# A change to a kernel

A Trainium2 kernel in raw Bass. Each change is traced through the code before it is run; then its result is given, and at the end why.

## The inputs

From the reference program:

~~~python
D_MODEL = 1024
BATCH = 1
SEQ = 512
DEPTH = 2
HEAD_DIM = 64
PLE_DIM = 256
GRID_W = 64
ROPE_THETA = 10000.0
RMS_EPS = 1e-6
D_FF = 2816
A_HEADS = 12
A_KV_HEADS = 4
A_GROUP = A_HEADS // A_KV_HEADS
A_RADIUS = 128
B_PAIRS = ((128, 1), (512, 4), (2048, 16))
B_SLOTS = 4
B_HEADS = B_SLOTS * len(B_PAIRS)
C_HEADS = D_MODEL // HEAD_DIM
NA_KH = 8
NA_KW = 16
A_Q = A_HEADS * HEAD_DIM
A_KV = A_KV_HEADS * HEAD_DIM
B_W = B_HEADS * HEAD_DIM
AB_IN = A_Q + 2 * A_KV + 3 * B_W
AB_OUT = A_Q + B_SLOTS * HEAD_DIM
C_IN = 3 * C_HEADS * HEAD_DIM
C_OUT = C_HEADS * HEAD_DIM
N_EVEN = (DEPTH + 1) // 2
N_ODD = DEPTH // 2
NEG_INF = -1e30
DEPTH_2 = 1
EPS = 1e-6
D_MIX = D_MODEL
HG_HEADS = 4
HG_DK = 128
HG_DV = 128
HG_WIDTH = HG_HEADS * HG_DV
HG_CHUNK = 64
NSA_HEADS = 8
NSA_KV_GROUPS = 2
NSA_HD = 64
NSA_WIDTH = NSA_HEADS * NSA_HD
NSA_KV = NSA_KV_GROUPS * NSA_HD
CMP_BLOCK = 32
CMP_STRIDE = 16
CMP_HIDDEN = 256
SEL_BLOCK = 64
N_SEL = 16
WINDOW = 512
Q_BLOCK = 128
TOP_K = 8
def setup_inputs(seed=0):
    out = dict(first_inputs(seed))
    for name, value in second_inputs(seed + 1).items():
        if name != "x":
            out[name + "_2"] = value
    return out
def setup_inputs(seed=0):
    import zlib
    import numpy as np
    out = dict(_drawn_inputs(seed))
    spreads = {}
    factors = {'sink_a': 56.32,
     'norm1_g_2': 2.969,
     'hg_norm_g_2': 16.467,
     'cmp_pos_k_2': 8.0,
     'cmp_b1_k_2': 60.97,
     'cmp_pos_v_2': 14.085,
     'cmp_b1_v_2': 64.0,
     'final_g_2': 7.93,
     'norm2_g_2': 4.7,
     'router_bias_2': 3.366}
    for name, (base, spread) in spreads.items():
        noise = np.random.default_rng([zlib.crc32(name.encode()), seed]).standard_normal(out[name].shape)
        drawn = base * np.exp(spread * noise) if base else spread * noise
        out[name] = __import__('jax').numpy.asarray(drawn.astype(out[name].dtype))
    for name, factor in factors.items():
        out[name] = (out[name] * factor).astype(out[name].dtype)
    return out
~~~

## The kernel

This version passes the check below. Parts that the changes do not touch are left out, as marked.

~~~python
from contextlib import ExitStack, contextmanager
import numpy as np
import concourse.bass as bass
from concourse import mybir
ALU = mybir.AluOpType
ACT = mybir.ActivationFunctionType
AX = mybir.AxisListType
F32 = mybir.dt.float32
F32R = mybir.dt.float32r
I32 = mybir.dt.int32
P = 128
T = 512
TT = T // P
D = 1024
KD = D // P
# ... lines 16 to 24 left out
TOP_K = 8
MAX_BLOCKS = T * TOP_K // P + N_EXP
MIN_BLOCKS = T * TOP_K // P
# ... lines 28 to 79 left out
        self.eng, self.sem, self.n, self.turn = eng, sem, 0, None
# ... lines 81 to 96 left out
def block_kernel(nc, dr, out, stop_at=None):
    with ExitStack() as ctx:
        def sb(name, n):
            return ctx.enter_context(nc.sbuf_tensor(name, [P, n], F32))
        def sem(name):
            return ctx.enter_context(nc.semaphore(name))
# ... lines 103 to 131 left out
        ps_t = ctx.enter_context(nc.psum_tensor("ps", [P, 8 * T], F32))
# ... lines 133 to 139 left out
        ps = tiles(ps_t[:, :], T)
# ... lines 141 to 209 left out
        def plan_ab():
            q, kk = tiles(big[:, 0:12 * T], T), tiles(big[:, 12 * T:20 * T], T)
            v = tiles(big[:, 20 * T:20 * T + 4 * D], D)
            units = []
            rows = [slice(64 * hf, 64 * hf + 64) for hf in range(2)]
            for p in range(6):
                for t in range(TT):
                    lo, hi = max(t - 1, 0), min(t + 2, TT)
                    n, a, b = (hi - lo) * P, (lo - t + 1) * P, 2 * (len(units) % 2)
                    units.append(dict(
                        mms=[(b + hf, 0, n, q[rows[hf], p, t * P:t * P + P], kk[rows[hf], p // 3, lo * P:hi * P])
# ... lines 221 to 226 left out
            for p in range(2):
                for t in range(TT):
                    tk = slice(t * P, t * P + P)
                    c0 = [[256 + (4 * g + 2 * p + hf) * HD for g in range(3)] for hf in range(2)]
                    units.append(dict(
                        mms=[(hf, 0, T, q[rows[hf], 6 + p, tk], kk[rows[hf], 2 + p, :]) for hf in range(2)]
                        + [(2 + hf, 0, P, q[rows[hf], 8 + p, tk], kk[rows[hf], 4 + p, tk]) for hf in range(2)]
                        + [(2 + hf, P, P, q[rows[hf], 10 + p, tk], kk[rows[hf], 6 + p, tk]) for hf in range(2)],
# ... lines 235 to 242 left out
        def plan_c():
            q, kk = tiles(big[:, 0:8 * T], T), tiles(big[:, 8 * T:16 * T], T)
            v = tiles(big[:, 16 * T:16 * T + 8 * D], D)
            units = []
            for p in range(8):
                for t in range(TT):
                    lo, b = C_LO[t], 2 * (len(units) % 2)
                    slot = len(units) // 2 % 3
                    units.append(dict(
                        mms=[(b + hf, 0, 256, q[64 * hf:64 * hf + 64, p, t * P:t * P + P], kk[64 * hf:64 * hf + 64, p, lo:lo + 256])
                             for hf in range(2)],
                        masks=[[(b + hf, 0, 256, mask[:, D * slot + T * (t % 2) + 256 * hf:D * slot + T * (t % 2) + 256 * hf + 256], 0)]
# ... lines 255 to 271 left out
        def plan_n():
# ... lines 273 to 275 left out
            rows = [slice(64 * hf, 64 * hf + 64) for hf in range(2)]
            units = []
            for p in range(4):
                for t in range(TT):
                    n, tk = (t + 1) * P, slice(t * P, t * P + P)
                    units.append(dict(
                        mms=[(2 * g + hf, n, qr[rows[hf], p, tk], kk[rows[hf], g, 0:n]) for g in range(2) for hf in range(2)],
# ... lines 283 to 285 left out
                        cmp=[(hf, q[rows[hf], p, tk], kcmp[rows[hf], :], (p * TT + t) * 32) for hf in range(2)]))
# ... lines 287 to 327 left out
        s_part = [xn_buf[:, 0:1536], xn_buf[:, 1536:3072], s_buf[:, 0:1536]]
        pt_part = [pt_buf[:, 0:1536], s_buf[:, 1536:3072]]
        v_shifted = sem("v_shifted")
        def scores_of(name, j, hf):
            a = 768 * hf if name == "ab" else 768 * hf + 256 * (j // 3 % 2)
            return s_part[j % 3][:, a:a + (768 if name == "ab" else 256)]
        def turned_of(name, j):
            return pt_part[j % 2] if name == "ab" else pt_part[j % 2][:, T * (j // 2 % 2):T * (j // 2 % 2) + T]
        S_SLOTS, PT_SLOTS = {"ab": 3, "c": 6}, {"ab": 2, "c": 4}
        negm_p, den_p, rden_p = ([small[:, a + 8 * j:a + 8 * j + 8] for j in range(2)] for a in (128, 144, 168))
        es_p, nsink = small[:, 160:168], small[:, 184:196]
        r_sb = acc[:, :]
        c_bias_in = [sem(f"c_bias_in{s}") for s in range(3)]
        p_in, p_upper, p_step = sem("p_in"), sem("p_upper"), sem("p_step")
        hg = {n: sem(f"hg_{n}") for n in ("mask_in", "sig", "ln", "diff", "e", "ql", "kl", "qk", "mul", "pv",
                                          "ex", "kx", "x_ps", "x_sb", "o_sq", "o_sum", "o_std", "o_out", "lbe")}
        cm = {n: sem(f"cm_{n}") for n in ("blk", "step")}
        rt = {n: sem(f"rt_{n}") for n in ("lg_sig",)}
        moe = {n: sem(f"moe_{n}") for n in ("sil_hid", "dn", "sh")}
        tab = {n: sem(f"tab_{n}") for n in (
            "const_in",
            "xt_ps", "xt_sb",
            "diag",
            "tok_ps", "tok_sb", "tok_out",
            "sel_rank",
            "pairs",
            "filled",
            "in",
            "scaled",
            "blocks", "ready")}
        gathered = [sem(f"gathered{s}") for s in range(2)]
        raw_in = [[sem(f"raw_in{s}{j}") for j in range(3)] for s in range(2)]
        raw_upper = [sem(f"raw_upper{j}") for j in range(3)]
        raw_parted = [sem(f"raw_parted{j}") for j in range(3)]
        bk = {n: sem(f"bk_{n}") for n in (
            "staged", "asked",
            "tx", "xh", "xt",
            "gua", "gu",
            "sil", "hid",
            "ht", "hth", "hts",
            "dn",
            "oev")}
        o_out = [sem(f"o_out{s}") for s in range(2)]
        ROWS, EARLY = 16, 4
        row_in = [sem(f"row_in{r}") for r in range(EARLY)]
        row_last = [sem(f"row_last{t}") for t in range(TT)]
        fin = {n: sem(f"fin_{n}") for n in ("row", "mm", "sum", "std", "y")}
        RAW = 2048
        raw = [[big[:, 12288:14336], big[:, 14336:16384], s_buf[:, 0:RAW]],
               [h_buf[:, 0:RAW], h_buf[:, RAW:2 * RAW], s_buf[:, RAW:2 * RAW]]]
        raw_hi = [hid_buf[:, 2 * j * RAW:(2 * j + 1) * RAW] for j in range(3)]
        raw_lo = [hid_buf[:, (2 * j + 1) * RAW:(2 * j + 2) * RAW] for j in range(3)]
        xg = [sq_buf[:, :], tmp_buf[:, :]]
        xgt_hi, xgt_lo = ([tiles(b[:, s * D:(s + 1) * D], P) for s in range(2)] for b in (w_hi_buf, w_lo_buf))
        o_sb = [stage_buf[:, s * D:(s + 1) * D] for s in range(2)]
        ht_at = 16384 + NS * SCMAX
        hid_t_hi, hid_t_lo = ([tiles(hid_buf[:, ht_at + (2 * j + s) * EXP_H:ht_at + (2 * j + s + 1) * EXP_H], P)
                               for s in range(2)] for j in range(2))
        tok = big[:, 12288:16384].rearrange("p (t n) -> p t n", n=D)
        x_tok, sh_tok = (b[:, :].rearrange("p (t n) -> p t n", n=D) for b in (mixed_buf, xn_buf))
        diag = tiles(pt_buf[:, 0:2 * D], P)
        g2_row, fin_row = rot[:, 0:D], [std[:, :], rstd[:, :]]
        rows = ([big[:, 12288 + r * D:12288 + (r + 1) * D] for r in range(4)] +
                [h_buf[:, r * D:(r + 1) * D] for r in range(4)] + [big[:, r * D:(r + 1) * D] for r in range(4, 12)])
        last_hi, last_lo = raw_hi[0], raw_lo[0]
        LATE = [(0, 4), (0, 5), (0, 6), (1, 4), (1, 5), (1, 6), (0, 7), (1, 7)] + [(t, k) for t in (2, 3) for k in range(4, 8)]
        late_row = {tk: rows[i] for i, tk in enumerate(LATE)}
        sil_b, hid_b = ([sil_buf[:, (2 * j + s) * EXP_H:(2 * j + s + 1) * EXP_H] for s in range(2)] for j in range(2))
        slot_r, slot_b, slot_w = (pt_buf[:, 1920 + 32 * j:1952 + 32 * j] for j in range(3))
        slot_f, slot_i = small[:, 0:32], small[:, 32:64].bitcast(I32)
        ssq, sdev, sinv = small[:, 64:68], small[:, 68:72], small[:, 72:76]
        before, iota_t = mask[:, 0:P], mask[:, P:P + T]
        iota_e2 = mask[:, 640:704]
        slot_no, tok_no = mask[:, 704:705], mask[:, 705:709]
        BLOCKS, NO_ROW = MAX_BLOCKS + 4, 4096
        tab_f, FAR = mask[:, 1024:1024 + BLOCKS], 16384
# ... lines 404 to 410 stand in the diff
        def u(phase):
            return BASE[phase][0]
        hg_b = [rstd[:, :]] + [xn_buf[:, (4 + hd) * T:(5 + hd) * T] for hd in range(1, 4)]
        hg_e = [tmp[:, 0, :], tmp[:, 1, :], s_buf[:, 5 * T:6 * T], s_buf[:, 6 * T:7 * T]]
        hg_kl, hg_ql = ([s_buf[:, (j + s) * T:(j + s + 1) * T] for s in range(2)] for j in (0, 2))
        cm_blk = [[mask[:, 1792 + l * 62:1792 + (l + 1) * 62] for l in range(16)],
                  [(acc if l < 8 else sq_buf)[:, (l // 8) * T + l % 8 * 62:(l // 8) * T + (l % 8 + 1) * 62] for l in range(16)]]
        cm_tok, cm_x, cm_t = mask[0:62, 1792:1792 + T], pt_buf[:, 5 * T:5 * T + 248], acc[:, 0:248]
        hg_masked = [tiles(b[:, 4 * T:5 * T], P) for b in (s_buf, pt_buf)]
        X_PAIRS = [(a, b) for a in range(TT) for b in range(a + 1, TT)]
        STAGES = ["ffn1_0", "mix_0", "ffn2_0", "ple_0", "ffn1_1", "mix_1", "ffn2_1", "ple_1", "mix_2", "moe"]
        if stop_at is not None:
            STAGES = STAGES[:STAGES.index(stop_at) + 1]
        ORDER = [ph for st in STAGES for ph in STAGE_PHASES[st]]
        def each_unit(eng, phase, part, work=None, lead=None, beside=0, hook=None):
            n = BASE[phase][1]
            step = 6 if phase.startswith("down") else 2
            then = ORDER[ORDER.index(phase) + 1:][:1]
            ahead = bool(then) and then[0] not in WHOLE
            def floats(j):
                return DOWN[j % 3] * P if phase.startswith("down") else UNIT
            def turn(i, last):
                for j in range(step):
                    if lead is not None and isinstance(i, int) and j == 1:
                        lead()
                    if not last or j + 2 < step:
                        part(phase, i, step, j + 2, floats((j + 2) % step))
                    if work is not None:
                        work(i, j)
            turns = n // step if ahead else n // step - 1
            if beside:
                with eng.Fori(0, beside) as i:
                    turn(i, False)
                work = None
                for i in range(beside, turns):
                    turn(i, False)
            elif hook is not None:
                for i in range(turns):
                    turn(i, False)
                    if i == 0:
                        hook()
            elif lead is not None:
# ... lines 453 to 463 left out
        def _(sp):
# ... lines 465 to 513 left out
            for st in STAGES:
# ... lines 515 to 531 left out
                elif st == "mix_1":
                    def bias(n):
                        sp.dma_start(mask[:, n % 3 * D:(n % 3 + 1) * D], dr["rpb"][n, :, :]).then_inc(c_bias_in[n % 3], 16)
# ... lines 535 to 543 left out
                    vs = tiles(big[:, 16 * T:16 * T + 8 * D], D)
# ... lines 545 to 617 left out
            if stop_at is None:
                for t in range(TT):
                    sp.wait_ge(fin["y"], t + 1)
                    sp.dma_start(out[t * P:(t + 1) * P, :], x_tok[:, t, :]).then_inc(out_done, 16)
# ... lines 622 to 627 left out
        def _(pe):
# ... lines 629 to 1066 left out
            def fill_table():
                for t in range(TT):
                    pe.wait_ge(tab["pairs"], t + 1)
                    pe.wait_ge(tab["scaled"], t + 1)
                    for k in range(TOP_K):
                        last = nc.tensor.matmul(ps[:, 6, 0:BLOCKS], at_r[t][:, k, :], at_b[t][:, k, :],
                                                start=(t == 0 and k == 0), stop=(t == TT - 1 and k == TOP_K - 1))
# ... lines 1074 to 1091 left out
            def turn_tokens(s, n, landed):
# ... lines 1093 to 1095 left out
                for k in range(KD):
                    last = nc.tensor.transpose(ps[:, k // 4, (k % 4) * P:(k % 4) * P + P], xg[s][:, k * P:k * P + P], eye[:, :])
# ... lines 1098 to 1107 left out
                    last.then_inc(bk["gua" if j == 0 else "gu"], 1)
            def turn_hidden(s, n):
                pe.wait_ge(bk["hid"], n + 1)
                for j in range(2):
                    last = nc.tensor.transpose(ps[:, 3, j * P:j * P + P], hid_b[s][:, j * P:j * P + P], eye[:, :])
                last.then_inc(bk["ht"], 1)
            def routed():
                pe.wait_ge(tab["ready"], 1)
                more_n = pe.value_load(n_more[0:1, 0:1], min_val=MIN_BLOCKS // 2 - 2, max_val=MAX_BLOCKS // 2 - 2)
                pe.sem_inc(bk["dn"], 1)
                pe.sem_inc(bk["oev"], 2)
                shared_between(range(4))
                turn_tokens(0, None, 16)
                shared_between(range(4, 6))
                turn_tokens(1, 1, 16)
                shared_between(range(6, KD))
                gate_up(0, 0)
                pe.wait_ge(moe["sh"], KD)
                turn_hidden(0, 0)
                def down(s, i, last=False):
                    pe.wait_ge(bk["hts"], i * 2 + (s + 1))
                    pe.wait_ge(raw_parted[2], i * 2 + (s + 1))
                    pe.wait_ge(bk["oev"], i * 2 + (s + 1))
                    wh, wl = (tiles(last_hi, D), tiles(last_lo, D)) if last else (tiles(raw_hi[2], D), tiles(raw_lo[2], D))
                    for n in range(2):
                        for j in range(2):
                            c = slice(n * T, (n + 1) * T)
                            done = three(ps[:, 4 + 2 * s + n, :], hid_t_hi[s][:, j, :], hid_t_lo[s][:, j, :],
                                         wh[:, j, c], wl[:, j, c], j == 0, j == 1)
                    done.then_inc(bk["dn"], 1)
                with pe.Fori(0, more_n + 1) as i:
                    for s in range(2):
                        turn_tokens(s, i * 2 + (s + 2), i * 16 + 32)
                        gate_up(1 - s, i * 2 + (s + 1))
                        down(s, i)
                        turn_hidden(1 - s, i * 2 + (s + 1))
                gate_up(1, more_n * 2 + 3)
                down(0, more_n + 1)
                turn_hidden(1, more_n * 2 + 3)
                down(1, more_n + 1, last=True)
                pe.wait_ge(bk["oev"], more_n * 2 + 6)
            def sum_rows():
# ... lines 1150 to 1160 stand in the diff
                    s = j % 2
                    pe.wait_ge(loaded[s], 16 * ((U + j) // 2 + 1))
                    w = tiles(stage[s], P)
                    for k in range(KD):
                        last = nc.tensor.matmul(ps[:, j, :], w[:, k, :], xn[:, k, :], start=(k == 0), stop=(k == KD - 1))
                    last.then_inc(units_done, 1)
            for st in STAGES:
                if st.startswith("ffn"):
                    ffn(st)
                elif st.startswith("ple"):
                    l = st[-1]
                    dense(f"pg_{l}", st)
                    pe.wait_ge(p_step, int(l) * 7 + 1)
                    U = u(f"pp_{l}")
                    pe.wait_ge(evac_done, U + 2)
                    for s in range(2):
                        pe.wait_ge(parted, CUT[f"pp_{l}"] + s + 1)
                        wh, wl = tiles(w_hi[s], T), tiles(w_lo[s], T)
                        for m in range(4):
                            for k in range(2):
                                c, t = slice(m * P, m * P + P), slice(k * T, k * T + T)
                                last = three(ps[:, 4 * s + m, :], wh[:, k, c], wl[:, k, c], p_hi[:, t], p_lo[:, t],
                                             k == 0, k == 1)
                            last.then_inc(units_done if m == 3 else p_step, 1)
                elif st == "mix_0":
                    pe.wait_ge(consts_in, 48)
                    dense("in_ab", st)
                    spread_rstd(st)
                    token_major("v_ab")
                    folded("ab")
                    dense("out_ab", "out_ab")
                elif st == "mix_1":
                    dense("in_c", st)
                    spread_rstd(st)
                    token_major("v_c")
                    folded("c")
                    dense("out_c", "out_c")
                elif st == "mix_2":
                    pe.wait_ge(evac_done, u("in_2") + 1)
                    norm_sum("norm1")
                    spread_factor("norm1")
                    dense("in_2", "norm1")
# ... lines 1203 to 1225 left out
        def _(act):
# ... lines 1227 to 1273 left out
            def norm(name, part=True, shift=None):
# ... lines 1275 to 1281 left out
                nc.scalar.activation(o, a, ACT.Sqrt, bias=eps_2 if name == "norm1" else eps[:, 0:1], scale=1.0 / D).then_inc(std_ready, 1)
# ... lines 1283 to 1357 left out
            def gated():
                units = n_units
                def evacuate(k, o):
                    act.wait_ge(att["pt_ready"], k + 1)
                    nc.scalar.activation(o, ps[:, 4 + k % 2, :], ACT.Copy).then_inc(att["pts"], 1)
                for i in range(len(units) + 2):
                    if i >= 2:
# ... lines 1365 to 1367 left out
                        for m, k in enumerate(units[j]["pieces"]):
                            evacuate(k, n_pt[j % 2][:, m * T:m * T + T])
                        if j == C_AT:
                            for hf in range(2):
                                evacuate(c_pieces[hf], c_pt[:, T * hf:T * hf + T])
# ... lines 1373 to 1436 left out
            for st in STAGES:
# ... lines 1438 to 1501 left out
                elif st == "moe":
                    def h_tokens(t):
                        act.wait_ge(tab["xt_ps"], t + 1)
                        b = 2 + 2 * (t % 2)
                        nc.scalar.activation(x_tok[:, t, :], ps_t[:, b * T:b * T + D], ACT.Copy).then_inc(tab["xt_sb"], 1)
# ... lines 1507 to 1517 left out
                    nc.scalar.activation(g2_row, ps_t[:, 0:D], ACT.Copy).then_inc(tab["tok_sb"], 1)
# ... lines 1519 to 1524 left out
                    for t in range(TT):
                        act.wait_ge(tab["tok_ps"], 2 + t + 1)
                        nc.scalar.activation(tok[:, t, :], ps_t[:, 2 * (t % 2) * T:2 * (t % 2) * T + D], ACT.Copy
# ... lines 1528 to 1536 left out
                    def shared_out(m):
                        act.wait_ge(moe["dn"], m + 1)
                        j, t = m // TT, m % TT
                        nc.scalar.activation(sh_tok[:, t, j * T:(j + 1) * T], ps[:, 4 + m % 4, :], ACT.Copy).then_inc(moe["sh"], 1)
# ... lines 1541 to 1545 left out
                    def tokens(s, n):
                        act.wait_ge(bk["tx"], n)
                        nc.scalar.activation(xgt_hi[s], tiles(ps_t[:, 0:D], P), ACT.Copy).then_inc(bk["xh"], 1)
                    def silu(s, n):
                        act.wait_ge(bk["gu"], n)
                        nc.scalar.activation(sil_b[s], ps[:, 2, 0:EXP_H], ACT.Silu).then_inc(bk["sil"], 1)
                    for m in range(KD):
                        shared_out(m)
                        if m == 1:
                            raw_part(0, 0, 16)
                        elif m == 3:
                            tokens(0, 1)
                            raw_part(0, 1, 16)
                        elif m == 5:
                            tokens(1, 2)
                    act.wait_ge(tab["blocks"], 1)
                    more_n = act.value_load(n_more[0:1, 0:1], min_val=MIN_BLOCKS // 2 - 2, max_val=MAX_BLOCKS // 2 - 2)
                    for s in range(2):
                        act.sem_inc(o_out[s], 16)
                    raw_part(1, 0, 16, (bk["gua"], 1))
                    silu(0, 1)
                    raw_part(1, 1, 16, (bk["gu"], 1))
                    def hidden_high(s, i):
                        act.wait_ge(bk["ht"], i * 2 + (s + 1))
                        nc.scalar.activation(hid_t_hi[s], tiles(ps[:, 3, 0:EXP_H], P), ACT.Copy).then_inc(bk["hth"], 1)
                    def evacuate(s, i):
                        act.wait_ge(bk["dn"], i * 2 + (s + 2))
                        act.wait_ge(o_out[s], i * 16 + 16)
                        b = 4 + 2 * s
                        nc.scalar.activation(o_sb[s], ps_t[:, b * T:b * T + D], ACT.Copy).then_inc(bk["oev"], 1)
                    with act.Fori(0, more_n + 1) as i:
                        for s in range(2):
                            hidden_high(s, i)
                            tokens(s, i * 2 + (s + 3))
                            raw_part(s, 2, i * 16 + 16, (bk["dn"], i * 2 + (s + 1)))
                            raw_part(s, 0, i * 16 + 32, (bk["gua"], i * 2 + (s + 2)))
                            silu(1 - s, i * 2 + (s + 2))
                            raw_part(s, 1, i * 16 + 32, (bk["gu"], i * 2 + (s + 2)))
                            evacuate(s, i)
                    hidden_high(0, more_n + 1)
                    raw_part(0, 2, more_n * 16 + 32, (bk["dn"], more_n * 2 + 3))
                    act.wait_ge(raw_in[1][2], more_n * 16 + 32)
                    act.wait_ge(bk["gua"], more_n * 2 + 4)
                    nc.scalar.activation(last_hi, raw[1][2], ACT.Copy).then_inc(raw_upper[2], 1)
# ... lines 1590 to 1601 stand in the diff
                        nc.scalar.activation(sdev[:, t:t + 1], ssq[:, t:t + 1], ACT.Sqrt, bias=eps[:, 0:1], scale=1.0 / D
                                             ).then_inc(fin["std"], 1)
        @block.gpsimd
        def _(pool):
            link = Chain(pool, pool_own)
            link(nc.gpsimd.memset(ones[:, :], 1.0))
            link(nc.gpsimd.memset(eps_2, EPS * EPS))
            nc.gpsimd.memset(eps[:, :], EPS).then_inc(set_up, 1)
            def lower(phase, turn, step, j, n=UNIT):
                s = j % 2
                pool.wait_ge(upper_done, turn * step + (CUT[phase] + j + 1))
                nc.gpsimd.tensor_tensor(w_lo[s][:, 0:n], stage[s][:, 0:n], w_hi[s][:, 0:n].bitcast(F32), ALU.subtract
                                        ).then_inc(parted, 1)
            def weights(phase):
                each_unit(pool, phase, lower)
            def hgrn():
                q, kk = tiles(big[:, R_HQ:R_HF], T), tiles(big[:, R_HF:R_HG], T)
                for i in range(28):
                    hd, lv = i // 7, i % 7
                    n = 8 * hd + lv
                    pool.wait_ge(hg["e"], i + 1)
                    if n >= 2:
                        pool.wait_ge(hg["qk"], n - 1)
                    half = 64 >> lv
                    o, a, b = (x.rearrange("p (n c) -> p n c", c=2 * half)[:, :, 0:half] for x in (hg_kl[n % 2], kk[:, hd, :], hg_e[i % 4]))
                    nc.gpsimd.tensor_tensor(o, a, b, ALU.mult).then_inc(hg["kl"], 1)
            for j in range(2):
                lower(ORDER[0], 0, 2, j)
            for st in STAGES:
                if st == "mix_1":
                    weights("in_c")
                    weights("v_c")
                    weights("out_c")
                elif st == "mix_2":
                    weights("in_2")
                    weights("tok_2")
                    hgrn()
                    for j in range(2):
                        lower("out_2", 0, 2, j)
                    weights("out_2")
                elif st != "moe":
                    if st == "mix_0":
# ... lines 1644 to 1646 left out
                else:
# ... lines 1648 to 1652 left out
                    for s in range(2):
                        link(nc.gpsimd.memset(xg[s], 0.0))
                    pool.wait_ge(tab["in"], 2)
                    more_n = pool.value_load(n_more[0:1, 0:1], min_val=MIN_BLOCKS // 2 - 2, max_val=MAX_BLOCKS // 2 - 2)
                    pool.wait_ge(tab["tok_out"], 16)
                    def gather(s, b, n):
                        nc.gpsimd.tensor_copy(idx[:, s:s + 1], tab_f[:, b]).then_inc(bk["staged"], 1)
                        pool.wait_ge(bk["staged"], n)
                        pool.sem_inc(bk["asked"], 1)
                        nc.gpsimd.indirect_dma_start(
                            out=xg[s], out_offset=None, in_=dr["tok"],
                            in_offset=bass.IndirectOffsetOnAxis(ap=idx[:, s:s + 1], axis=0),
                            bounds_check=T - 1, oob_is_err=False).then_inc(gathered[s], 16)
                    for s in range(2):
                        gather(s, slice(s, s + 1), s + 1)
                    pool.wait_ge(bk["tx"], 1)
                    gather(0, slice(2, 3), 3)
                    with pool.Fori(0, more_n) as i:
                        for s in range(2):
                            pool.wait_ge(bk["tx"], i * 2 + (s + 2))
                            gather(1 - s, bass.ds(i * 2 + (s + 3), 1), i * 2 + (s + 4))
                    pool.wait_ge(bk["tx"], more_n * 2 + 2)
                    gather(1, bass.ds(more_n * 2 + 3, 1), more_n * 2 + 4)
                    def fetch(row, t, k, done):
                        pool.sem_inc(bk["asked"], 1)
                        n = t * TOP_K + k
                        nc.gpsimd.indirect_dma_start(
                            out=row.bitcast(I32), out_offset=None, in_=dr["slots"].rearrange("b p n -> (b p) n"),
                            in_offset=bass.IndirectOffsetOnAxis(ap=slot_i[:, n:n + 1], axis=0)).then_inc(done, 16)
                    for s in range(2):
                        pool.wait_ge(o_out[s], more_n * 16)
                    for k in range(EARLY):
                        if k == 2:
                            pool.wait_ge(o_out[0], more_n * 16 + 16)
                            pool.wait_ge(bk["gu"], more_n * 2 + 4)
                        elif k == 3:
                            pool.wait_ge(o_out[1], more_n * 16 + 16)
                            pool.wait_ge(bk["dn"], more_n * 2 + 4)
                        for t in range(TT):
                            if k < 2 and t % 2 == 0:
                                pool.wait_ge(raw_parted[t // 2], more_n * 2 + (3 + k))
                            fetch(rows[k * TT + t], t, k, row_in[k])
                    for i, (t, k) in enumerate(LATE):
                        if i == 0:
                            for s in range(2):
                                pool.wait_ge(o_out[s], more_n * 16 + 32)
                            pool.wait_ge(o_out[0], more_n * 16 + 48)
                        if k == 7 and t == 0:
                            pool.wait_ge(o_out[1], more_n * 16 + 48)
                        pool.wait_ge(fin["row"], max(i, k == 4 and 4 * t) + 1)
                        fetch(rows[i], t, k, row_last[t] if k == 7 else row_in[t])
        @block.vector
        def _(dve):
            link = Chain(dve, dve_own)
            dve.wait_ge(cols_in, 16)
            dve.wait_ge(set_up, 1)
            dve.sem_inc(evac_done, 2)
            dve.sem_inc(ada["used"], 8)
            def clear_squares():
                link(nc.vector.memset(acc[:, :], 0.0))
            def add_square(hm):
                link(nc.vector.tensor_tensor(sq[:, 0, :], hm, hm, ALU.mult))
                link(nc.vector.tensor_tensor(acc[:, :], acc[:, :], sq[:, 0, :], ALU.add))
            def inverse(name):
                dve.wait_ge(std_ready, NORM_N[name] + 1)
                nc.vector.reciprocal(inv_first if name == "first" else inv_tok, std_tok).then_inc(factor, 1)
            def norm(name, dst):
                gain = col(f"g_{name}")
                inverse(name)
                dve.wait_ge(factor, FACTOR_AT[name] + 2)
                for k in range(KD):
                    ins = nc.vector.scalar_tensor_tensor(out=dst[:, k, :], in0=h[:, k, :], scalar=gain[:, k:k + 1], in1=ps[:, SUM_BANK[name], :],
                                                         op0=ALU.mult, op1=ALU.mult)
                    ins.then_inc(xn_ready, 1)
            def raw_operand(name, m):
                if isinstance(m, int):
                    o, hi, a, g = x_lo[:, m, :], x_hi[:, m, :], h[:, m, :], col(f"g_{name}")[:, m:m + 1]
                else:
                    o, hi, a = (b[:, bass.ds(m * T, T)] for b in (x_lo_buf, x_hi_buf, h_buf))
                    g = col(f"g_{name}")[:, bass.ds(m, 1)]
                hi = hi.bitcast(F32)
                if name == "mix_1":
                    o, hi, a = o.rearrange("p (c r) -> p c r", r=8), hi.rearrange("p (c r) -> p c r", r=8), by_column(a)
                nc.vector.scalar_tensor_tensor(out=o, in0=a, scalar=g, in1=hi, op0=ALU.mult, op1=ALU.subtract).then_inc(x_ready, 1)
            def spread_scale(name):
                dve.wait_ge(factor, FACTOR_AT[name] + 2)
                return nc.vector.tensor_copy(rstd[:, :], ps[:, SUM_BANK[name], :])
            def scale(name):
                if name in BY_TOKEN:
                    inverse(name)
                    link(spread_scale(name))
                    return
                dve.wait_ge(std_ready, NORM_N[name] + 1)
                o, a = rstd[:, :], std[:, :]
                if name == "mix_1":
                    o, a = o.rearrange("p (c r) -> p c r", r=8), by_column(a)
# ... lines 1749 to 2118 left out
            def hgrn():
# ... lines 2120 to 2144 left out
                for n in range(33):
# ... lines 2146 to 2162 left out
                    if lv == 4:
# ... lines 2164 to 2166 left out
                        nc.vector.tensor_copy(xn_buf[:, 0:6 * P], ps_t[:, 2 * T:2 * T + 6 * P]).then_inc(hg["x_sb"], 1)
# ... lines 2168 to 2225 left out
            def tables():
                wr, sel = tiles(s_buf[:, 1024:1280], N_EXP), tiles(s_buf[:, 2560:2816], N_EXP)
                far, nth = tiles(s_buf[:, 2816:3072], N_EXP), tiles(s_buf[:, 3072:3328], N_EXP)
                terms = tiles(pt_buf[:, 0:TOP_K * N_EXP], N_EXP)
# ... lines 2230 to 2251 left out
                for t in range(TT):
                    ins = nc.vector.max(m8[:, t * TOP_K:(t + 1) * TOP_K], far[:, t, :])
# ... lines 2254 to 2260 left out
                for t in range(TT):
                    c = slice(t * TOP_K, (t + 1) * TOP_K)
                    nc.vector.tensor_tensor(at_r[t], iota_t[:, None, 0:P].to_broadcast([P, TOP_K, P]),
                                            slot_r[:, c, None].to_broadcast([P, TOP_K, P]), ALU.is_equal)
                    nc.vector.tensor_tensor(at_b[t], iota_t[:, None, 0:BLOCKS].to_broadcast([P, TOP_K, BLOCKS]),
                                            slot_b[:, c, None].to_broadcast([P, TOP_K, BLOCKS]), ALU.is_equal
# ... lines 2267 to 2273 left out
                for t in range(TT):
                    for k in range(TOP_K):
                        n = t * TOP_K + k
                        ins = nc.vector.scalar_tensor_tensor(
                            out=terms[:, k, :], in0=nth[:, t, :], scalar=float(k + 1), in1=wr[:, t, :],
                            op0=ALU.is_equal, op1=ALU.mult, accum_out=slot_w[:, n:n + 1])
# ... lines 2280 to 2288 left out
            def routed():
# ... lines 2290 to 2294 left out
                    dve.wait_ge(bk["sil"], n)
                    nc.vector.tensor_tensor(hid_b[s], sil_b[s], ps[:, 2, EXP_H:2 * EXP_H], ALU.mult).then_inc(bk["hid"], 1)
                def tokens(s, n):
                    dve.wait_ge(bk["xh"], n)
                    nc.vector.tensor_tensor(xgt_lo[s], tiles(ps_t[:, 0:D], P), xgt_hi[s].bitcast(F32), ALU.subtract
                                            ).then_inc(bk["xt"], 1)
                dve.wait_ge(tab["in"], 2)
                dve.sem_inc(tab["ready"], 1)
                more_n = dve.value_load(n_more[0:1, 0:1], min_val=MIN_BLOCKS // 2 - 2, max_val=MAX_BLOCKS // 2 - 2)
                raw_part(0, 0, 1)
                tokens(0, 1)
                raw_part(0, 1, 1)
                tokens(1, 2)
                hidden(0, 1)
                raw_part(1, 0, 2)
                raw_part(1, 1, 2)
                def hidden_low(s, i):
                    dve.wait_ge(bk["hth"], i * 2 + (s + 1))
                    nc.vector.tensor_tensor(hid_t_lo[s], tiles(ps[:, 3, 0:EXP_H], P), hid_t_hi[s].bitcast(F32),
                                            ALU.subtract).then_inc(bk["hts"], 1)
                with dve.Fori(0, more_n + 1) as i:
                    for s in range(2):
                        hidden_low(s, i)
                        tokens(s, i * 2 + (s + 3))
                        raw_part(s, 2, i * 2 + (s + 1))
                        hidden(1 - s, i * 2 + (s + 2))
                        raw_part(s, 0, i * 2 + (s + 3))
                        raw_part(s, 1, i * 2 + (s + 3))
                hidden_low(0, more_n + 1)
                raw_part(0, 2, more_n * 2 + 3)
                dve.wait_ge(raw_upper[2], more_n * 2 + 4)
                nc.vector.tensor_tensor(last_lo, raw[1][2], last_hi.bitcast(F32), ALU.subtract).then_inc(raw_parted[2], 1)
                hidden(1, more_n * 2 + 4)
                hidden_low(1, more_n + 1)
            def add_row(n):
                k, t = n // TT, n % TT
                if t == 0:
                    dve.wait_ge(row_in[k], 64)
                if k >= 1:
                    dve.wait_ge(fin["row"], n - TT + 1)
                w = slot_w[:, t * TOP_K + k:t * TOP_K + k + 1]
                nc.vector.scalar_tensor_tensor(out=sh_tok[:, t, :], in0=rows[n], scalar=w, in1=sh_tok[:, t, :],
                                               op0=ALU.mult, op1=ALU.add).then_inc(fin["row"], 1)
# ... lines 2338 to 2352 stand in the diff
                    link(nc.vector.reciprocal(sinv[:, t:t + 1], sdev[:, t:t + 1]))
                    for n in range(2):
                        c = slice(n * T, (n + 1) * T)
# ... lines 2356 to 2361 stand in the diff
                        final_norm(t - 1)
                final_norm(TT - 1)
            for st in STAGES:
                if st.startswith("ffn"):
                    ffn(st)
                elif st.startswith("ple"):
                    l = st[-1]
                    scale(st)
                    g = tiles(big[:, 0:8 * T], T)
                    U = u(f"pg_{l}")
                    for m in range(KD):
                        dve.wait_ge(units_done, U + m + 1)
                        if m >= 2:
                            dve.wait_ge(gate_ready, KD * GATED[st] + m - 1)
                        nc.vector.tensor_tensor(tmp[:, m % 2, :], ps[:, m % 2, :], rstd[:, :], ALU.mult).then_inc(evac_done, 1)
                        if m == 2 and st in ADA_SUMS:
                            modulation(st)
                        if m == 3:
                            dve.wait_ge(p_upper, int(l) + 1)
                            nc.vector.tensor_tensor(p_lo, p_buf, p_hi.bitcast(F32), ALU.subtract).then_inc(p_step, 1)
                    U = u(f"pp_{l}")
                    dve.wait_ge(gate_ready, KD * GATED[st] + KD)
                    for s in range(2):
                        for m in range(4):
                            k = 4 * s + m
                            if m == 3:
                                dve.wait_ge(units_done, U + s + 1)
                            else:
                                dve.wait_ge(p_step, int(l) * 7 + 3 * s + m + 2)
                            link(nc.vector.tensor_tensor(g[:, k, :], g[:, k, :], ps[:, k, :], ALU.mult))
                            nc.vector.tensor_tensor(h[:, k, :], h[:, k, :], g[:, k, :], ALU.add).then_inc(h_ready, 1)
                        dve.wait_ge(h_ready, H_AT[st] - KD + 4 * s + 4)
                        dve.sem_inc(evac_done, 1)
                    if l == "0" and stop_at != st:
                        for k in range(KD):
                            dve.wait_ge(x_hi_ready, PART_AT["ffn1_1"] + k + 1)
                            raw_operand("ffn1_1", k)
                elif st == "mix_0":
                    dve.wait_ge(consts_in, 48)
                    scale(st)
                    nc.vector.tensor_tensor(cos_r, cos, rstd[:, :], ALU.mult)
                    link(nc.vector.tensor_tensor(sin_r, sin, rstd[:, :], ALU.mult))
# ... lines 2404 to 2409 left out
                    token_units("v_ab", 0, 3, 20 * T, D)
# ... lines 2411 to 2414 left out
                elif st == "mix_1":
# ... lines 2416 to 2420 left out
                    token_units("v_c", 0, 2, 16 * T, 2 * D)
# ... lines 2422 to 2528 left out
def _lay_out(i):
# ... lines 2530 to 2535 left out
    for l in range(2):
        for k, n in enumerate(("ffn1", "ffn2")):
            g, up = f(f"{n}_w_gate")[l], f(f"{n}_w_up")[l]
            both = np.concatenate([g.reshape(D, NF, 1, P), up.reshape(D, NF, 1, P)], axis=2).reshape(D, 2 * FF)
# ... lines 2540 to 2558 left out
    a["rpb"] = np.stack(bias, axis=1).reshape(8, 2, 2, 2, P, 256).transpose(0, 2, 4, 3, 1, 5).reshape(16, P, D)
# ... lines 2560 to 2573 left out
    a["exp_dn"] = dn.reshape(N_EXP, 2, P, D).transpose(0, 2, 1, 3).reshape(N_EXP, P, -1)
# ... lines 2575 to 2590 left out
def _program(nc, arrays, stop_at=None):
    dr = {n: nc.dram_tensor(f"in_{n}", a.shape, F32, kind="ExternalInput").ap() for n, a in arrays.items()}
    dr["tok"] = nc.dram_tensor("tokens", [T, D], F32, kind="Internal").ap()
    dr["slots"] = nc.dram_tensor("slot_rows", [MAX_BLOCKS, P, D], I32, kind="Internal").ap()
    out = nc.dram_tensor("out_0", [T, D], F32, kind="ExternalOutput").ap()
    block_kernel(nc, dr, out, stop_at)
def kernel(**inputs):
# ... lines 2598 to 2603 left out
    return np.ascontiguousarray(r.results[0]["out_0"]).reshape(1, T, D)
~~~

## The check

Each version is built for the chip and then run in the instruction-level simulator with its race detector on. The run must end, and the outputs must be finite and agree with the reference within bounds. A version can fail by a data race, a semaphore race, a deadlock, NaN or inf, wrong values, a read of memory that it has not written, or a refusal by the build. The simulator fills memory that was never written with NaN and refuses most reads of bytes that still belong to an earlier tile.

## Change 1, to the kernel above

~~~diff
--- before.py
+++ after.py
@@ -404,7 +404,7 @@
         at_r = [tiles(big[:, 8192 + t * TOP_K * P:8192 + (t + 1) * TOP_K * P], P) for t in range(TT)]
         at_b = [tiles(big[:, t * TOP_K * BLOCKS:(t + 1) * TOP_K * BLOCKS], BLOCKS) for t in range(TT)]
         lg_t = tmp_buf[0:N_EXP, 0:T]
-        eye_w = [xg[1][:, j * P:(j + 1) * P] for j in range(8)] + [xg[0][:, j * P:(j + 1) * P] for j in range(4)]
+        eye_w = [xg[1][:, j * P:(j + 1) * P] for j in range(8)] + [xg[0][:, j * P:(j + 1) * P] for j in range(8)]
         idx = mask[:, 1400:1402].bitcast(I32)
         n_more = mask[:, 1404:1405].bitcast(I32)
         block_row = mask[0:1, 2752:2752 + P].bitcast(I32)
@@ -1150,11 +1150,14 @@
                 for t in range(TT):
                     if t == 0:
                         pe.wait_ge(tab["scaled"], TT + 1)
-                    pe.wait_ge(row_in[t], 64 + 48)
-                    for k in range(EARLY, 7):
+                    for k in range(EARLY, TOP_K):
+                        if k == EARLY:
+                            pe.wait_ge(row_in[t], 64 + 48)
+                        elif k == TOP_K - 1:
+                            pe.wait_ge(row_last[t], 16)
                         for c in range(2):
-                            last = nc.tensor.matmul(ps[:, 2 * t + c, :], eye_w[3 * t + k - EARLY], late_row[t, k][:, c * T:(c + 1) * T],
-                                                    start=(k == EARLY), stop=(k == 6))
+                            last = nc.tensor.matmul(ps[:, 2 * t + c, :], eye_w[4 * t + k - EARLY], late_row[t, k][:, c * T:(c + 1) * T],
+                                                    start=(k == EARLY), stop=(k == TOP_K - 1))
                     last.then_inc(fin["mm"], 1)
             def expert_gu(U, units):
                 for j in units:
@@ -1590,12 +1593,12 @@
                     silu(1, more_n * 2 + 4)
                     evacuate(0, more_n + 1)
                     hidden_high(1, more_n + 1)
-                    evacuate(1, more_n + 1)
                     act.wait_ge(bk["tx"], more_n * 2 + 4)
                     for j, w in enumerate(eye_w):
-                        n = j // 3 * TOP_K + EARLY + j % 3
+                        n = j // 4 * TOP_K + EARLY + j % 4
                         last = nc.scalar.activation(w, eye[:, :], ACT.Copy, scale=slot_w[:, n:n + 1])
                     last.then_inc(tab["scaled"], 1)
+                    evacuate(1, more_n + 1)
                     for t in range(TT):
                         act.wait_ge(fin["sum"], t + 1)
                         link(nc.scalar.activation(sil_buf[:, :], sh_tok[:, t, :], ACT.Square, accum_out=ssq[:, t:t + 1]))
@@ -2338,15 +2341,15 @@
             def combine():
                 for n in range(EARLY * TT):
                     add_row(n)
+                def gated_early(t):
+                    y = sh_tok[:, t, :]
+                    dve.wait_ge(fin["row"], (EARLY - 1) * TT + t + 1)
+                    link(nc.vector.tensor_tensor(y, y, g2_row, ALU.mult))
+                    link(nc.vector.tensor_tensor(y, y, x_tok[:, t, :], ALU.add))
                 def add_late(t):
                     y = sh_tok[:, t, :]
                     dve.wait_ge(fin["mm"], t + 1)
-                    dve.wait_ge(fin["row"], (EARLY - 1) * TT + t + 1)
-                    link(nc.vector.tensor_tensor(y, y, ps_t[:, 2 * t * T:2 * t * T + D], ALU.add))
-                    dve.wait_ge(row_last[t], 16)
-                    w = slot_w[:, t * TOP_K + 7:t * TOP_K + 8]
-                    link(nc.vector.scalar_tensor_tensor(out=y, in0=late_row[t, 7], scalar=w, in1=y, op0=ALU.mult, op1=ALU.add))
-                    link(nc.vector.tensor_tensor(y, y, g2_row, ALU.mult))
+                    link(nc.vector.tensor_tensor(x_tok[:, t, :], ps_t[:, 2 * t * T:2 * t * T + D], g2_row, ALU.mult))
                     nc.vector.tensor_tensor(y, y, x_tok[:, t, :], ALU.add).then_inc(fin["sum"], 1)
                 def final_norm(t):
                     dve.wait_ge(fin["std"], t + 1)
@@ -2356,6 +2359,8 @@
                         ins = nc.vector.scalar_tensor_tensor(out=x_tok[:, t, c], in0=sh_tok[:, t, c], scalar=sinv[:, t:t + 1],
                                                              in1=fin_row[n], op0=ALU.mult, op1=ALU.mult)
                     ins.then_inc(fin["y"], 1)
+                for t in range(TT):
+                    gated_early(t)
                 for t in range(TT):
                     add_late(t)
                     if t >= 1:
~~~

### Trace

1. The hunks in order.
 - `eye_w`: 12 diagonal tiles become 16. The new ones are `xg[0]` columns 512 to 1023, that is `sq_buf`.
 - `sum_rows` on PE: k runs 4 to 7 instead of 4 to 6, with a new wait on `row_last[t]`, index `4 * t + k - EARLY`, and stop at k = 7. Banks are 2t and 2t+1.
 - ACT: `evacuate(1, more_n + 1)` moves behind the scaling, and `n` uses `j // 4` and `j % 4`.
 - DVE: `gated_early(t)` is new. `add_late` loses its row, `row_last` and weight lines and writes `x_tok[:, t, :]`.
 - DVE: a loop of `gated_early` runs before the `add_late` loop.

2. Index agreement between ACT and PE. ACT writes j with `n = j // 4 * TOP_K + EARLY + j % 4`: j=0 gives 4, j=3 gives 7, j=4 gives 12, j=9 gives 21, j=15 gives 31. PE reads tile `4 * t + k - EARLY`: (0,4) is 0, (0,7) is 3, (1,4) is 4, (2,5) is 9, (3,7) is 15. Slot column t*8+k is 4, 7, 12, 21, 31. They match. `xg[0]` is used as a whole as a transpose source over KD = 8 tiles of 128, so tiles 4 to 7 are inside it.

3. Are the new columns of `xg[0]` free when ACT writes them? With m = `more_n`, gathers number 2 + 1 + 2m + 1 = 2m+4, and `turn_tokens` runs 2 + 2(m+1) = 2m+4 times. ACT holds at `act.wait_ge(bk["tx"], more_n * 2 + 4)`. The increment line of `turn_tokens` is left out, but the Pool and ACT counts use it as one per block. Each transpose set covers all eight k tiles of `xg[s]`, so the last reads and the gathers feeding them are behind that wait. `gathered` feeds `landed`, so no DMA is in flight. Closed by the `tx` wait, which did not move relative to the scaling.

4. Slot weight column 31, newly read by ACT. It is written by the `scalar_tensor_tensor` with `accum_out=slot_w[:, n:n + 1]`, n = t*8+k, last at t=3, k=7. The increment after the loop is left out. Column 31 is the last of those writes, so any increment that covers column 30 by being attached at the end of tile 3 covers 31 too, and DVE's later `tab`/`bk` increments come after it on DVE's strict FIFO queue. ACT has passed many `bk` waits that depend on DVE, such as `bk["ht"]`, fed by `bk["hid"]`. Nothing printed leaves it unordered.

5. Can moving `evacuate(1, m+1)` lock or race? `oev` starts at 2. The loop adds 2(m+1), and `evacuate(0, m+1)` makes 2m+5. PE's last `down(1, m+1, last=True)` waits `oev` ≥ 2(m+1)+2 = 2m+4, already met, and `hts` from `hidden_high(1)`, still before. The `tx` wait is fed in the loop's last pass, before any of this. The scaling therefore waits for nothing that needs the moved evacuation. PE ends `routed` with `pe.wait_ge(bk["oev"], more_n * 2 + 6)`, which only the moved evacuation meets. Its `dn` wait is 2(m+1)+3 = 2m+5. PE increments `dn` once at start, 2(m+1) times in the loop and twice after, 2m+5 in all. It is met.

6. PSUM banks. The moved evacuation reads banks 6 and 7 (b = 4 + 2). `sum_rows` writes them at t=3, after that `oev` wait, assuming it follows `routed`; its call is left out. Bank 3 is read last by `hidden_low(1)`, whose `hts` PE waited on in `down`. No pair is left together. While `add_late(t)` reads 2t and 2t+1, PE writes higher banks. `fin["mm"]` sits on the last matmul of t, and the Trainium skill's TensorE page states that matmuls complete in program order, so bank 2t is complete as well.

7. Accumulation. For each bank the first matmul has k = 4 start, and 5, 6, 7 follow. The two c groups alternate but use different banks, so the Trainium skill's PSUM page on zero regions raises no clash. The stop at k=7 matches the range end.

8. The row operands. `row_in[t]` gets 4 × 16 = 64 from early row k = t, and 48 from late k = 4, 5, 6. Row k = 7 goes to `row_last[t]` by `row_last[t] if k == 7 else row_in[t]`. So 112 and 16 are full totals, and no partial DMA can fill them. `late_row[0, 7]` is `rows[6]`, (1,7) is `rows[7]`, (2,7) is `rows[11]`, (3,7) is `rows[15]`, all `big` or `h_buf` slices, the same kinds of operand as (1,5) in `rows[4]` and (2,4) in `rows[8]`. F32 on both sides. The new contraction mixes partitions through zeros, so a non-finite row would spread. The rows fetched are routed block rows for the chosen experts, each already consumed through its weight.

9. Does a late fetch depend on something later? Pool waits `fin["row"]` at most 16, and DVE issues all 16 `add_row` before `gated_early`. The `o_out[1]` ≥ 16m+48 wait needs the store of the second-last s=1 block or later: initial 16, plus one per store, m+2 stores in all, giving 16m+48 after the last store. That needs the moved evacuation, which step 5 shows is reached. PE's t=0 then waits on `row_last[0]`, which nothing of PE's or DVE's `add_late` holds. No cycle.

10. `gated_early(t)`. `fin["row"]` ≥ 13 + t: `add_row(12 + t)` produces exactly count 13 + t, so `sh_tok[:, t, :]` holds all four early terms. Both operations are chained by `link`; the body of `Chain` is left out. `x_tok` and `g2_row` were written by ACT at the start of the stage; DVE's `bk["xh"]` waits are on later ACT instructions, and ScalarE's queue is strict FIFO, so both are in place even without the former `fin["mm"]` wait.

11. `add_late(t)`. It overwrites `x_tok[:, t, :]` with late sum × g2. The only earlier reader is `gated_early(t)`, linked. One PSUM input and one SBUF input are legal. Then y gains it. Result: early·g2 + x + late·g2, equal to the old (early + late)·g2 + x up to rounding.

12. Is `x_tok` overwritten again too early? `final_norm(t)` writes it after `fin["std"]` ≥ t+1. That follows ACT's wait on `fin["sum"]` ≥ t+1, raised by the instruction which read `x_tok[:, t, :]`. SP stores only after `fin["y"]`. Tile t+1's overwrite touches another slice. Closed.

13. Weighing. No fault was found. The riskiest new access is ACT's write of diagonals into `xg[0]` columns 512 to 1023, closed by `act.wait_ge(bk["tx"], more_n * 2 + 4)`; next is the reuse of `x_tok`, closed by `link` and the chain through `fin["sum"]`. The unseen remainder includes the call order around `sum_rows` and the `Chain` body. The forecast is that the version passes.

Verdict before the run: it passes the check (chance of passing: 91 in 100).

### Result

The version passed the check. It also gave the right result on a Trainium2 chip.

## Why change 1 passed

A near version failed with a semaphore race:

~~~text
SemaphoreRace: PE (I-7599) waits for semaphore $243 row_in0 >= 112, which can be met by Pool (I-10482) (incremented it to 16), Pool (I-10486) (incremented it to 32), Pool (I-10491) (incremented it to 48), Pool (I-10495) (incremented it to 64), Pool (I-10563) (incremented it to 80), Pool (I-10568) (incremented it to 96), Pool (I-10573) (incremented it to 112) and also by Pool (I-10482) (incremented it to 16), Pool (I-10486) (incremented it to 32), Pool (I-10491) (incremented it to 48), Pool (I-10495) (incremented it to 64), Pool (I-10568) (incremented it to 96), Pool (I-10573) (incremented it to 112), Pool (I-10594) (incremented it to 128): on hardware the wait may pass after either.
~~~

From that version to this one:

~~~diff
--- before.py
+++ after.py
@@ -371,4 +371,5 @@
         ROWS, EARLY = 16, 4
         row_in = [sem(f"row_in{r}") for r in range(EARLY)]
+        row_last = [sem(f"row_last{t}") for t in range(TT)]
         fin = {n: sem(f"fin_{n}") for n in ("row", "mm", "sum", "std", "y")}
         RAW = 2048
@@ -1154,5 +1155,5 @@
                             pe.wait_ge(row_in[t], 64 + 48)
                         elif k == TOP_K - 1:
-                            pe.wait_ge(row_in[t], 64 + 64)
+                            pe.wait_ge(row_last[t], 16)
                         for c in range(2):
                             last = nc.tensor.matmul(ps[:, 2 * t + c, :], eye_w[4 * t + k - EARLY], late_row[t, k][:, c * T:(c + 1) * T],
@@ -1703,5 +1704,5 @@
                             pool.wait_ge(o_out[1], more_n * 16 + 48)
                         pool.wait_ge(fin["row"], max(i, k == 4 and 4 * t) + 1)
-                        fetch(rows[i], t, k, row_in[t])
+                        fetch(rows[i], t, k, row_last[t] if k == 7 else row_in[t])
         @block.vector
         def _(dve):
~~~

The change makes PE wait twice per token tile: once before k = 4 for late rows 4 to 6, and again before k = 7. That is the place where it could break most easily. `row_in[t]` stands at 64 after the four early fetches and at 112 after late rows 4, 5 and 6. The fourth late row is kept off it by `fetch(rows[i], t, k, row_last[t] if k == 7 else row_in[t])`, paired with `pe.wait_ge(row_last[t], 16)`. So 112 is the full total of `row_in[t]`, and no other set of fetches can reach it.

The near version sent all four late rows to `row_in[t]` and waited for `64 + 48`, then `64 + 64`. The message gives two ways to reach 112 on `row_in0`: with Pool I-10563, or without it and with I-10594, which takes the semaphore to 128. I-10594 is likely the k = 7 fetch of tile 0 and I-10563 its k = 4 fetch. In the second case PE could multiply a row that has not landed. The deciding rule comes from the message, and the Trainium skill's DMA page supports it: the completions of DMAs are not ordered by their queue, and DMAs in flight that share a semaphore can fill each other's count.

The trace in hindsight. The forecast was right. Step 8 decided it: 64 + 48 = 112 on `row_in[t]` and 16 on `row_last[t]` are full totals. Step 9 has a false phrase, "needs the store of the second-last s=1 block or later": 16 + 16(m + 2) = 16m + 48, so only the last s=1 store meets that wait, as the rest of that sentence computes. Its finding stands. These counts agree with the code: 2m+4 gathers, `dn` 2m+5, and slot columns 4 to 31. Steps 3, 4, 6 and 10 leaned on left-out lines: the `tx` increment, the weight increment, the call place of `sum_rows`, and the `Chain` body. The pass settles those doubts for the checked run.

To carry over. When a wait on a semaphore shared by several DMAs is placed before the last of them is counted, check that each increment it does not count is ordered after the wait or after the increments it counts; otherwise change that, for example by giving the later DMA its own semaphore, as here.
